# A change to a kernel

A Trainium2 kernel in Tile for eight cores. Each change is traced through the code before it is run; then its result is given, and at the end why.

## The reference

~~~python
import jax, jax.numpy as jnp
from jax import lax
import numpy as np
D_MODEL = 1024
BATCH = 1
SEQ = 1024
DEPTH = 1
N_Q_HEADS = 8
N_KV_HEADS = 2
HEAD_DIM = 64
Q_GROUP = N_Q_HEADS // N_KV_HEADS
ATT_WIDTH = N_Q_HEADS * HEAD_DIM
KV_WIDTH = N_KV_HEADS * HEAD_DIM
WINDOW = 128
ATT_BLOCK = 128
SGU_WIDTH = D_MODEL // 2
SGU_GROUPS = 8
SGU_GROUP_DIM = SGU_WIDTH // SGU_GROUPS
SGU_CHUNK = 128
N_BRANCHES = 2
IN_WIDTH = ATT_WIDTH + 2 * KV_WIDTH + 2 * SGU_WIDTH + N_BRANCHES * D_MODEL
D_FF = 256 * ((8 * D_MODEL // 3 + 255) // 256)
CONV_WIDTH = 3
NORM_EPS = 1e-6
NEG_INF = -1e30
kernel_name = "hybrid_gated_swa_sgu_convffn"
def rmsnorm(x, gain):
    xf = x.astype(jnp.float32)
    y = xf * lax.rsqrt(jnp.mean(xf * xf, axis=-1, keepdims=True) + NORM_EPS)
    return (y * gain.astype(jnp.float32)).astype(x.dtype)
def alibi_slopes():
    return jnp.exp2(-8.0 * (jnp.arange(N_Q_HEADS, dtype=jnp.float32) + 1.0) / N_Q_HEADS)
def sliding_window_attention(q, k, v, q_gain, k_gain, sinks):
    B, S, _ = q.shape
    nb = S // ATT_BLOCK
    q = rmsnorm(q.reshape(B, S, N_Q_HEADS, HEAD_DIM), q_gain)
    k = rmsnorm(k.reshape(B, S, N_KV_HEADS, HEAD_DIM), k_gain)
    v = v.reshape(B, S, N_KV_HEADS, HEAD_DIM)
    qb = q.reshape(B, nb, ATT_BLOCK, N_KV_HEADS, Q_GROUP, HEAD_DIM)
    def band(t):
        tp = jnp.pad(t, ((0, 0), (ATT_BLOCK, 0), (0, 0), (0, 0)))
        tp = tp.reshape(B, nb + 1, ATT_BLOCK, N_KV_HEADS, HEAD_DIM)
        return jnp.concatenate([tp[:, :-1], tp[:, 1:]], axis=2)
    kb, vb = band(k), band(v)
    scores = jnp.einsum('bnqhgd,bnkhd->bnhgqk', qb, kb,
                        preferred_element_type=jnp.float32) * (HEAD_DIM ** -0.5)
    qi = jnp.arange(ATT_BLOCK)[:, None]
    kj = jnp.arange(2 * ATT_BLOCK)[None, :]
    dist = qi + ATT_BLOCK - kj
    key_pos = jnp.arange(nb)[:, None] * ATT_BLOCK - ATT_BLOCK + kj
    valid = ((dist >= 0) & (dist < WINDOW))[None] & (key_pos >= 0)[:, None, :]
    slopes = alibi_slopes().reshape(N_KV_HEADS, Q_GROUP)
    alibi = -slopes[:, :, None, None] * dist.astype(jnp.float32)[None, None]
    scores = jnp.where(valid[None, :, None, None], scores + alibi[None, None], NEG_INF)
    sink = jnp.broadcast_to(
        sinks.astype(jnp.float32).reshape(1, 1, N_KV_HEADS, Q_GROUP, 1, 1),
        scores.shape[:-1] + (1,))
    probs = jax.nn.softmax(jnp.concatenate([scores, sink], axis=-1), axis=-1)[..., :-1]
    out = jnp.einsum('bnhgqk,bnkhd->bnqhgd', probs.astype(v.dtype), vb)
    return out.reshape(B, S, ATT_WIDTH)
def chunked_spatial_gating(u, v, sgu_gain, w_s, b_s):
    B, S, _ = u.shape
    nc = S // SGU_CHUNK
    u = jax.nn.gelu(u)
    v = rmsnorm(jax.nn.gelu(v), sgu_gain)
    vc = v.reshape(B, nc, SGU_CHUNK, SGU_GROUPS, SGU_GROUP_DIM)
    causal = jnp.tril(jnp.ones((SGU_CHUNK, SGU_CHUNK), dtype=bool))
    w = jnp.where(causal[None], w_s, 0)
    mixed = jnp.einsum('gij,bcjgd->bcigd', w, vc) + b_s.T[:, :, None]
    return u * mixed.reshape(B, S, SGU_WIDTH)
def conv_gated_mlp(h, w_up, conv_w, conv_b, w_down):
    S = h.shape[1]
    z = h @ w_up
    zp = jnp.pad(z, ((0, 0), (CONV_WIDTH - 1, 0), (0, 0)))
    zc = conv_b
    for tap in range(CONV_WIDTH):
        zc = zc + conv_w[tap] * zp[:, tap:tap + S]
    gate, val = jnp.split(zc, 2, axis=-1)
    return (jax.nn.silu(gate) * val) @ w_down
def setup_float32(seed: int = 0) -> dict:
    key = jax.random.key(0)
    ks = jax.random.split(key, 20)
    f32 = jnp.float32
    def nrm(k, shape, scale):
        return jax.random.normal(k, shape, f32) * scale
    return {
        "x": nrm(ks[0], (BATCH, SEQ, D_MODEL), 1.0),
        "mix_norm": 1.0 + nrm(ks[1], (DEPTH, D_MODEL), 0.05),
        "w_in": nrm(ks[2], (DEPTH, D_MODEL, IN_WIDTH), D_MODEL ** -0.5),
        "q_norm": 1.0 + nrm(ks[3], (DEPTH, HEAD_DIM), 0.05),
        "k_norm": 1.0 + nrm(ks[4], (DEPTH, HEAD_DIM), 0.05),
        "sinks": nrm(ks[5], (DEPTH, N_Q_HEADS), 0.5),
        "sgu_norm": 1.0 + nrm(ks[6], (DEPTH, SGU_WIDTH), 0.05),
        "w_s": nrm(ks[7], (DEPTH, SGU_GROUPS, SGU_CHUNK, SGU_CHUNK), SGU_CHUNK ** -0.5),
        "b_s": 1.0 + nrm(ks[8], (DEPTH, SGU_GROUPS, SGU_CHUNK), 0.1),
        "w_oa": nrm(ks[9], (DEPTH, ATT_WIDTH, D_MODEL), ATT_WIDTH ** -0.5),
        "w_ob": nrm(ks[10], (DEPTH, SGU_WIDTH, D_MODEL), SGU_WIDTH ** -0.5),
        "w_out": nrm(ks[11], (DEPTH, D_MODEL, D_MODEL), D_MODEL ** -0.5),
        "ffn_norm": 1.0 + nrm(ks[12], (DEPTH, D_MODEL), 0.05),
        "w_up": nrm(ks[13], (DEPTH, D_MODEL, 2 * D_FF), D_MODEL ** -0.5),
        "conv_w": nrm(ks[14], (DEPTH, CONV_WIDTH, 2 * D_FF), CONV_WIDTH ** -0.5),
        "conv_b": nrm(ks[15], (DEPTH, 2 * D_FF), 0.02),
        "w_down": nrm(ks[16], (DEPTH, D_FF, D_MODEL), D_FF ** -0.5),
    }
def reference_float32(x, mix_norm, w_in, q_norm, k_norm, sinks, sgu_norm, w_s, b_s,
              w_oa, w_ob, w_out, ffn_norm, w_up, conv_w, conv_b, w_down):
    splits = (ATT_WIDTH,
              ATT_WIDTH + KV_WIDTH,
              ATT_WIDTH + 2 * KV_WIDTH,
              ATT_WIDTH + 2 * KV_WIDTH + SGU_WIDTH,
              ATT_WIDTH + 2 * KV_WIDTH + 2 * SGU_WIDTH,
              ATT_WIDTH + 2 * KV_WIDTH + 2 * SGU_WIDTH + D_MODEL)
    for l in range(DEPTH):
        h = rmsnorm(x, mix_norm[l])
        proj = h @ w_in[l]
        q, k, v, su, sv, g_a, g_b = jnp.split(proj, splits, axis=-1)
        y_att = sliding_window_attention(q, k, v, q_norm[l], k_norm[l], sinks[l])
        y_sgu = chunked_spatial_gating(su, sv, sgu_norm[l], w_s[l], b_s[l])
        merged = (jax.nn.sigmoid(g_a) * (y_att @ w_oa[l])
                  + jax.nn.sigmoid(g_b) * (y_sgu @ w_ob[l]))
        x = x + merged @ w_out[l]
        x = x + conv_gated_mlp(rmsnorm(x, ffn_norm[l]), w_up[l], conv_w[l], conv_b[l], w_down[l])
    return x
_drawn_inputs = setup_float32
def setup_float32(seed=0):
    import zlib
    import numpy as np
    out = dict(_drawn_inputs(seed))
    spreads = {}
    factors = {'q_norm': 7.881, 'k_norm': 8.0, 'sinks': 200.0, 'sgu_norm': 4.398, 'conv_b': 4.12}
    for name, (base, spread) in spreads.items():
        noise = np.random.default_rng([zlib.crc32(name.encode()), seed]).standard_normal(out[name].shape)
        drawn = base * np.exp(spread * noise) if base else spread * noise
        out[name] = __import__('jax').numpy.asarray(drawn.astype(out[name].dtype))
    for name, factor in factors.items():
        out[name] = (out[name] * factor).astype(out[name].dtype)
    return out
def setup_inputs():
    return {k: jnp.asarray(v).astype(jnp.bfloat16) for k, v in setup_float32(0).items()}
def reference(**inputs):
    out = reference_float32(**{k: v.astype(jnp.float32) for k, v in inputs.items()})
    return jax.tree.map(lambda v: v.astype(jnp.bfloat16), out)
~~~

## The kernel

This version passes the check below. Lines that stand in the diff are not repeated here, as marked.

~~~python
import numpy as np
import ml_dtypes
from concourse import bass, mybir
from concourse.kernels.custom_comms.operand import get_peer_info
from concourse.libnrt import ArmIdentity
G = [list(range(8))]
ARMS = [ArmIdentity(k, n=128) for k in range(128)]
PA = {a.logical: a.pa for a in ARMS}
BF = mybir.dt.bfloat16
F32 = mybir.dt.float32
A = mybir.AluOpType
AF = mybir.ActivationFunctionType
# ... lines 13 to 18 stand in the diff
    shape[dim] = n
    return ap.broadcast_to(shape)
def input_shard_spec():
    return {}
def _consts():
    bf = ml_dtypes.bfloat16
    i = np.arange(128)
    m_own = (i[:, None] <= i[None, :]).astype(np.float32)
    big = np.concatenate([np.eye(128), m_own, 1.0 - m_own], 1)
    slopes = 2.0 ** -(np.arange(8) + 1.0)
    feat = np.zeros((8, 128, 22))
    for c in range(8):
        for b in range(2):
            for h in range(4):
                s = slopes[c % 2 * 4 + h]
                feat[c, :, (b * 4 + h) * 2] = -s * (b * 128 + i)
                feat[c, :, (b * 4 + h) * 2 + 1] = s
        for b in range(3):
            feat[c, :, 16 + b * 2] = 1.0
            feat[c, :, 17 + b * 2] = -1e30 if c < 2 and b == 0 else i + (b - 1) * 128.0
    mask = (i[None, :] <= i[:, None]).astype(np.int32)
    ind = np.zeros((4, 2, 128))
    for g in range(4):
        ind[g, g // 2, (g % 2) * 64:(g % 2) * 64 + 64] = 1.0
    return big.astype(bf), feat.reshape(1024, 22).astype(bf), mask, ind.reshape(4, 256).astype(bf)
def kernel(tc, ins, outs):
    nc = tc.nc
    out = outs[0]
    big_h, feat_h, mask_h, ind_h = _consts()
    big_d = nc.inline_tensor(big_h, name="c_big")
    feat_d = nc.inline_tensor(feat_h, name="c_feat")
    mask_d = nc.inline_tensor(mask_h, name="c_mask")
    ind_d = nc.inline_tensor(ind_h, name="c_ind")
    x = ins["x"][0]
    w_in = ins["w_in"][0].rearrange("(a p) f -> p a f", p=128)
    w_oa = ins["w_oa"][0].rearrange("(a p) f -> p a f", p=128)
    w_ob = ins["w_ob"][0].rearrange("(a p) f -> p a f", p=128)
# ... lines 56 to 67 stand in the diff
    SYNC = mybir.DependencyInfo(mybir.DependencyClass.Sync, mybir.DependencyReason.SCHED_ONLY)
    with tc.sbuf_pool(name="sb", bufs=1) as sb, tc.sbuf_pool(name="wp", bufs=22) as wp, \
            tc.psum_pool(name="ps", bufs=8) as ps:
# ... lines 71 to 80 stand in the diff
        def ld_cols(src, off, dyn=None):
            t = wtile([128, 8, 256])
            sl = bass.ds(dyn + off, 256) if dyn is not None else slice(off, off + 256)
            for k in range(2):
# ... lines 85 to 90 stand in the diff
        nc.scalar.dma_start(out=big[:], in_=big_d[:, :])
        ident = big[:, 0:128]
# ... lines 93 to 103 stand in the diff
        mask = sb.tile([128, 128], mybir.dt.int32, name="mask")
# ... lines 105 to 113 stand in the diff
        nc.sync.dma_start(out=snk[:], in_=bc(ins["sinks"][:, bass.ds(half * 4, 4)], 0, 128))
        ld(xs[0][:], x[bass.ds(prv * 128, 128), :])
        win["sv"] = ld_cols(w_in, 1280, half * 256)
        wsr = sb.tile([128, 4, 128], BF, name="wsr")
        ld(wsr[:], ins["w_s"][0][bass.ds(half * 4, 4)].rearrange("g i j -> i g j"))
        sgg = sb.tile([128, 256], BF, name="sgg")
        nc.sync.dma_start(out=sgg[:], in_=bc(ins["sgu_norm"][:, bass.ds(half * 256, 256)], 0, 128))
# ... lines 121 to 129 stand in the diff
            t = wtile([128, 4, 512])
            for k, hs in enumerate((half, other)):
                ld(t[:, k * 2:k * 2 + 2, :], src[:, bass.ds(hs * 2, 2), bass.ds(half * 512, 512)])
            wab.append(t)
        wo = []
        for n in range(2):
            t = wtile([128, 4, 512])
            for k in range(2):
                ld(t[:, k * 2:k * 2 + 2, :], w_o[:, bass.ds(half * 4 + k * 2, 2), n * 512:(n + 1) * 512])
# ... lines 139 to 159 stand in the diff
        for j in range(6):
            k0, k1 = j * 2, min(j * 2 + 2, NFF)
            t = wtile([128, 2, 1024])
            for k in range(k0, k1):
                ld(t[:, k - k0:k - k0 + 1, :], w_dn[:, bass.ds(half * NFF + k, 1), :])
                wd[k] = t[:, k - k0, :]
        gsr = sb.tile([128, 2], F32, name="gsr")
        yl = sb.tile([128, 2, 2, 256], BF, name="yl")
        yr = sb.tile([128, 2, 2, 256], BF, name="yr")
        xr = sb.tile([128, 2, 512], BF, name="xr")
        hr = sb.tile([128, 8, 128], BF, name="hr")
        hal = sb.tile([128, 2, 16], BF, name="hal")
        dr = sb.tile([128, 2, 512], BF, name="dr")
        evs = [sb.tile([128, 8, b - a], BF, name=f"ev{i}") for i, (a, b) in enumerate(CH)]
# ... lines 174 to 179 stand in the diff
                n *= d
            nc.gpsimd.tensor_scalar(dst, src, eps, None, A.add)
            nc.gpsimd.tensor_tensor(dst, dst, nhalf[:, 0:n], A.pow)
        with tc.collective(replica_groups=G,
                           shared_outs=[gsr[:], yr[:, 0], yr[:, 1], xr[:, 0], xr[:, 1], hr[:], hal[:, 0], hal[:, 1], dr[:, 0], dr[:, 1]]
                           + [e[:] for e in evs],
                           sems=10 + len(CH)) as cc, \
                tc.manual_schedule(engines={E.PE, E.Activation, E.DVE, E.Pool, E.SP}):
            s_gs, s_ya, s_ys, s_x0, s_x1, s_h0, s_ho, s_hp, s_d0, s_d1 = cc.sems[0:10]
            s_o = cc.sems[10:]
            def send(arm, to, dst, src, sem):
                info = get_peer_info(arm.pa, PA[to])
                cc.remote_dma(dst, src, remote_sem=sem, pid=info.peer_pid,
                              routing_id=info.peer_routing_id, dma_engine_mask=info.peer_dma_mask)
            def inc(src, dst):
                return bin(get_peer_info(PA[src], PA[dst]).peer_dma_mask).count("1")
            def pair_send(dst, src, sem):
                for arm in tc.SwitchCoreId(n=128, engines=[E.Pool]):
                    send(arm, arm.logical ^ 1, dst, src, sem)
            hx = sb.tile([128, 8, 3, 128], BF, name="hx")
            pv = sb.tile([128, 104], F32, name="pv")
            xns = {}
            def stats(b):
                xt = xs[b]
                sq = sb.tile([128, 1024], BF, name="scr", tag="scr", bufs=2)
# ... lines 205 to 217 stand in the diff
                for hh in range(2):
                    pt = bank(BF, 512)
                    for a in range(4):
                        c = hh * 4 + a
                        nc.tensor.transpose(pt[:, a * 128:(a + 1) * 128], xn[:, c * 128:(c + 1) * 128], ident)
                    if hh == 0:
                        nc.vector.tensor_tensor(hx[:, 0:4, b, :], pt[:].rearrange("p (a t) -> p a t", a=4),
                                                bc(pv[:, 0:4].unsqueeze(2), 2, 128), A.mult)
# ... lines 226 to 231 stand in the diff
            stats(1)
            stats(2)
            normed(1)
# ... lines 235 to 271 stand in the diff
            kss = sb.tile([128, 3], F32, name="kss")
# ... lines 273 to 282 stand in the diff
                    nc.tensor.matmul(SV[:, b * 256:(b + 1) * 256], hx[:, k, 1 + b, :], win["sv"][:, k, :], start=k == 0, stop=k == 7)
            qT = sb.tile([66, 8, 128], BF, name="qT")
            for g in range(2):
                qTp = bank(BF, 512)
                for hh in range(4):
                    nc.tensor.transpose(qTp[0:66, hh * 128:(hh + 1) * 128], qa[:, g * 4 + hh, :], ident)
                nc.scalar.activation(qT[:, g * 4:g * 4 + 4, :].rearrange("p h t -> p (h t)"), qTp[0:66, :], AF.Identity, scale=qsc[:])
            kTp = bank(BF, 384)
            for j in range(3):
                nc.tensor.transpose(kTp[0:66, j * 128:(j + 1) * 128], ka[:, j, :], ident)
            kT = sb.tile([66, 3, 128], BF, name="kT")
            nc.scalar.copy(kT[:].rearrange("p j t -> p (j t)"), kTp[0:66, :])
            wT = sb.tile([128, 4, 128], BF, name="wT")
            wTp = bank(BF, 512)
            for g in range(4):
                nc.tensor.transpose(wTp[:, g * 128:(g + 1) * 128], wsr[:, g, :], ident)
            nc.vector.tensor_tensor(wT[:], wTp[:].rearrange("p (g i) -> p g i", g=4), bc(m_own.unsqueeze(1), 1, 4), A.mult)
            tg = [sb.tile([128, 4, 256], F32, name=f"tg{s}") for s in range(2)]
            gps = {}
            def gates(s, c):
                gp = bank()
                for t in range(2):
                    for k in range(8):
                        nc.tensor.matmul(gp[:, t * 256:(t + 1) * 256], win["g", s, c][:, k, t * 128:(t + 1) * 128], hx[:, k, 1:3, :],
                                         start=k == 0, stop=k == 7)
                gps[s, c] = gp
            def gtanh(s, c):
                nc.scalar.activation(tg[s][:, c * 2:c * 2 + 2, :].rearrange("p c t -> p (c t)"), gps[s, c][:], AF.Tanh, scale=0.5)
            negm = sb.tile([128, 8], F32, name="negm")
            den = sb.tile([128, 8], F32, name="den")
            es = sb.tile([128, 8], F32, name="es")
            rec = sb.tile([128, 8], F32, name="rec")
            P = sb.tile([128, 8, 128], BF, name="P")
            sps = []
            for b in range(2):
                sp = bank()
                so = bank()
                sps.append((sp, so))
# ... lines 321 to 326 stand in the diff
                sp3 = sp[:].rearrange("p (h t) -> p h t", h=4)
# ... lines 328 to 340 stand in the diff
            gates(0, 0)
            gv = sb.tile([128, 2, 256], F32, name="gv")
            gss = sb.tile([128, 2], F32, name="gss")
            gsq = sb.tile([128, 2, 256], F32, name="scr", tag="scr", bufs=2)
            nc.scalar.activation(gv[:].rearrange("p b c -> p (b c)"), SV[:], AF.Gelu_apprx_tanh)
# ... lines 346 to 359 stand in the diff
            PT3 = PTp[:].rearrange("p (h t) -> p h t", h=8)
            for h in range(8):
                nc.tensor.transpose(PTp[:, h * 128:(h + 1) * 128], P[:, h, :], ident)
            for b in range(2):
# ... lines 364 to 371 stand in the diff
                    o = yp[par * 64:(par + 1) * 64, b * 256:(b + 1) * 256]
                    for j, pt in enumerate((PTv, PTo)):
                        nc.tensor.matmul(o, vb[:, b + j, :], pt[:, b * 4 + par:b * 4 + 4:2, :],
# ... lines 375 to 382 stand in the diff
            rstd(grs[:], grs[:], 512e-6)
            nc.gpsimd.tensor_scalar(grs[:], grs[:], 512.0 ** 0.5, None, A.mult)
            vn = sb.tile([128, 2, 256], BF, name="vn")
            for b in range(2):
                nc.vector.scalar_tensor_tensor(vn[:, b, :], gv[:, b, :], grs[:, b:b + 1], sgg[:], A.mult, A.mult)
            mp = bank()
            for t in range(2):
                nc.tensor.matmul(mp[:, t * 256:(t + 1) * 256], ind[:, t, :], bsp[:], start=t == 0, stop=False, skip_group_check=True)
            for t in range(2):
                for b in range(2):
                    for par in range(2):
                        g = t * 2 + par
                        nc.tensor.matmul(mp[par * 64:(par + 1) * 64, t * 256 + b * 128:t * 256 + (b + 1) * 128],
# ... lines 396 to 403 stand in the diff
                if not rem:
                    mm[s, c] = bank()
                yy = yr if rem else yl
                for t in range(2):
                    for k in range(2):
# ... lines 409 to 427 stand in the diff
                om = bank()
                for k in range(4):
                    nc.tensor.matmul(om[:], mT4[:, k, bass.ds(pother, 1), :], wo[n][:, k, :], start=k == 0, stop=k == 3)
                nc.scalar.copy(xsn[:, n], om[:])
                pair_send(xr[:, n], xsn[:, n], (s_x0, s_x1)[n])
            x2 = sb.tile([128, 1024], F32, name="x2")
            x2b = sb.tile([128, 1024], BF, name="x2b")
            s2 = sb.tile([128, 2], F32, name="s2")
            sq2 = sb.tile([128, 1024], BF, name="scr", tag="scr", bufs=2)
            ow = []
            for n in range(2):
                om = bank()
# ... lines 440 to 460 stand in the diff
                tp = bank()
                for t in range(4):
# ... lines 463 to 469 stand in the diff
            for arm in tc.SwitchCoreId(n=128, engines=[E.Pool]):
                L = arm.logical
                r = L % 8
                if r % 2 == 0:
                    send(arm, L + 1, hal[:, 1], hl[:], s_ho)
                    nc.gpsimd.tensor_copy(hal[:, 0], hl[:])
                elif r < 7:
                    send(arm, L + 1, hal[:, 1], hl[:], s_ho)
                    send(arm, L + 2, hal[:, 0], hl[:], s_hp)
                if r > 0:
                    cc.wait_inc(s_ho, inc(L - 1, L), acquire=[hal[:, 1]])
                if r > 1 and r % 2 == 1:
                    cc.wait_inc(s_hp, inc(L - 2, L), acquire=[hal[:, 0]])
# ... lines 483 to 488 stand in the diff
            zs = {}
            EARLY = 3
            def up_own(i):
# ... lines 492 to 498 stand in the diff
                        nc.tensor.matmul(zs[v, i][:, 0:132], wup_of[v, i][:, k, :], H[:, k, 0:132], start=k == 0, stop=k == 7)
            def up(i):
                for v in range(2):
                    zs[v, i] = bank()
                    for k in range(8):
                        nc.tensor.matmul(zs[v, i][:, 0:260], wup_of[v, i][:, k, :], H[:, k, :], start=k == 0, stop=k == 7)
            def conv(i):
                cv = []
                for v in range(2):
                    z = zs[v, i][:, 0:260].rearrange("p (s t) -> p s t", s=2)
                    c = 16 + v * NFF + i
                    t0 = sb.tile([128, 2, 128], F32, name=f"t0{v}", tag=f"t0{v}", bufs=3)
                    nc.scalar.activation(t0[:], z[:, :, 2:130], AF.Identity, bias=pv[:, c + 6 * NFF:c + 6 * NFF + 1],
                                         scale=pv[:, c + 4 * NFF:c + 4 * NFF + 1])
                    nc.vector.scalar_tensor_tensor(t0[:], z[:, :, 1:129], pv[:, c + 2 * NFF:c + 2 * NFF + 1], t0[:], A.mult, A.add)
                    nc.vector.scalar_tensor_tensor(t0[:], z[:, :, 0:128], pv[:, c:c + 1], t0[:], A.mult, A.add)
                    cv.append(t0)
                return cv
# ... lines 517 to 523 stand in the diff
            for i in range(NFF):
                if i < EARLY:
                    up_rest(i)
                else:
                    up(i)
                cv = conv(i)
                if prev is not None:
                    glu(i - 1, prev)
                prev = cv
            glu(NFF - 1, prev)
            dsn = sb.tile([128, 2, 512], BF, name="dsn")
            ob = [bank(), bank()]
            for n in range(2):
                for k in range(NFF - 1):
                    nc.tensor.matmul(ob[n][:], gT[:, 0, k, :], wd[k][:, n * 512:(n + 1) * 512], start=k == 0, stop=False)
            for n in range(2):
                nc.tensor.matmul(ob[n][:], gT[:, 0, NFF - 1, :], wd[NFF - 1][:, n * 512:(n + 1) * 512], start=False, stop=True)
                nc.scalar.copy(dsn[:, n], ob[n][:])
                pair_send(dr[:, n], dsn[:, n], (s_d0, s_d1)[n])
            for n in range(2):
                cc.wait_inc((s_d0, s_d1)[n], 16, acquire=[dr[:, n]])
                nc.vector.tensor_tensor(x2[:, n * 512:(n + 1) * 512], x2[:, n * 512:(n + 1) * 512], dr[:, n], A.add)
            for ci, (a, b) in enumerate(CH):
                o = bank(F32, b - a)
                for k in range(NFF):
                    nc.tensor.matmul(o[:], gT[:, 1, k, :], wd[k][:, a:b], start=k == 0, stop=k == NFF - 1)
                yt = sb.tile([128, b - a], BF, name=f"yt{ci}")
                nc.vector.tensor_tensor(yt[:], o[:], x2[:, a:b], A.add)
                for arm in tc.SwitchCoreId(n=128, engines=[E.Pool, E.SP]):
                    L = arm.logical
                    r = L % 8
                    send(arm, L - r, evs[ci][:, r, :], yt[:], s_o[ci])
                    if r == 0:
                        cc.wait_inc(s_o[ci], sum(inc(L + j, L) for j in range(8)), acquire=[evs[ci][:]])
                        nc.sync.dma_start(out=out[0].rearrange("(r p) f -> p r f", r=8)[:, :, a:b], in_=evs[ci][:])
~~~

## The check

Each version is built for the chip and then run in the instruction-level simulator with its race detector on. The run must end, and the outputs must be finite and agree with the reference within bounds. A version can fail by a data race, a semaphore race, a deadlock, NaN or inf, wrong values, a read of memory that it has not written, or a refusal by the build. The simulator fills memory that was never written with NaN and refuses most reads of bytes that still belong to an earlier tile. Tile gives a tile its slot at its first write; tiles of one tag take their slots in the order in which the code first writes them, while other ready work may be reordered; a deadlock over slots is found when the kernel is built.

## Change 1, to the kernel above

~~~diff
--- before.py
+++ after.py
@@ -13,6 +13,7 @@
 AX = mybir.AxisListType
 NFF = 11
 LIM = 4
+NWARM = 12
 CH = [(0, 256), (256, 512), (512, 768), (768, 1024)]
 def bc(ap, dim, n):
     shape = list(ap.shape)
@@ -56,12 +57,6 @@
     w_o = ins["w_out"][0].rearrange("(a p) f -> p a f", p=128)
     w_up = ins["w_up"][0].rearrange("(a p) f -> p a f", p=128)
     w_dn = ins["w_down"][0].rearrange("(a p) f -> p a f", p=128)
-    pid = nc.sync.partition_id()
-    half = pid % 2
-    other = (half + 1) % 2
-    pair0 = (pid + 8 - half) % 8
-    pair1 = (pair0 + 1) % 8
-    prv = (pair0 + 7) % 8
     phalf = nc.tensor.partition_id() % 2
     pother = (phalf + 1) % 2
     E = mybir.EngineType
@@ -71,10 +66,10 @@
         def bank(dt=F32, n=512):
             return ps.tile([128, n], dt, name="bank", tag="bank")
         loads = []
-        def ld(out, in_):
+        def ld(out, in_, lim=LIM):
             i = nc.sync.dma_start(out=out, in_=in_)
-            if len(loads) >= LIM:
-                tc.add_manual_dep(i.ins, loads[-LIM].ins.name, SYNC, reason="bounded queue")
+            if len(loads) >= lim:
+                tc.add_manual_dep(i.ins, loads[-lim].ins.name, SYNC, reason="bounded queue")
             loads.append(i)
         def wtile(shape):
             return wp.tile(shape, BF, name="wchunk", tag="wchunk")
@@ -85,6 +80,14 @@
                 ld(t[:, k * 4:(k + 1) * 4, :], src[:, k * 4:(k + 1) * 4, sl])
             return t
         xs = [sb.tile([128, 1024], BF, name=f"x{b}") for b in range(3)]
+        win = {}
+        win["kv"] = ld_cols(w_in, 512)
+        pid = nc.sync.partition_id()
+        half = pid % 2
+        pair0 = (pid + 8 - half) % 8
+        pair1 = (pair0 + 1) % 8
+        prv = (pair0 + 7) % 8
+        other = (half + 1) % 2
         ld(xs[1][:], x[bass.ds(pair0 * 128, 128), :])
         ld(xs[2][:], x[bass.ds(pair1 * 128, 128), :])
         big = sb.tile([128, 384], BF, name="big")
@@ -93,11 +96,11 @@
         m_own = big[:, 128:256]
         m_prev = big[:, 256:384]
         prm0 = sb.tile([16, 128], BF, name="prm0")
-        prm = sb.tile([88, 128], BF, name="prm")
+        prm = sb.tile([NFF, 8, 128], BF, name="prm")
         nc.scalar.dma_start(out=prm0[0:8, :], in_=ins["mix_norm"][0].rearrange("(a f) -> a f", f=128))
         nc.scalar.dma_start(out=prm0[8:16, :], in_=ins["ffn_norm"][0].rearrange("(a f) -> a f", f=128))
-        cw = ins["conv_w"][0].rearrange("t (v h f) -> t v h f", v=2, h=2)
-        cb = ins["conv_b"][0].rearrange("(v h f) -> v h f", v=2, h=2)
+        cw = ins["conv_w"][0].rearrange("t (v h i f) -> (t v) h i f", v=2, h=2, f=128)
+        cb = ins["conv_b"][0].rearrange("(v h i f) -> v h i f", v=2, h=2, f=128)
         gqk = sb.tile([64, 2], BF, name="gqk")
         nc.scalar.dma_start(out=gqk[:, 0:1], in_=ins["q_norm"][0].rearrange("(d o) -> d o", o=1))
         nc.scalar.dma_start(out=gqk[:, 1:2], in_=ins["k_norm"][0].rearrange("(d o) -> d o", o=1))
@@ -105,9 +108,7 @@
         nc.scalar.dma_start(out=mask[:], in_=mask_d[:, :])
         ind = sb.tile([4, 2, 128], BF, name="ind")
         nc.scalar.dma_start(out=ind[:], in_=ind_d[:, :].rearrange("g (t c) -> g t c", t=2))
-        win = {}
         win["q"] = ld_cols(w_in, 0, half * 256)
-        win["kv"] = ld_cols(w_in, 512)
         feat = sb.tile([128, 22], BF, name="feat")
         nc.sync.dma_start(out=feat[:], in_=feat_d[bass.ds(pid * 128, 128), :])
         snk = sb.tile([128, 4], BF, name="snk")
@@ -121,9 +122,8 @@
         bsp = sb.tile([4, 2, 128], BF, name="bsp")
         for b in range(2):
             nc.sync.dma_start(out=bsp[:, b, :], in_=ins["b_s"][0][bass.ds(half * 4, 4), :])
-        win["g", 0, 0] = ld_cols(w_in, 1792, half * 512)
         win["su"] = ld_cols(w_in, 768, half * 256)
-        for s, c in ((0, 1), (1, 0), (1, 1)):
+        for s, c in ((0, 0), (0, 1), (1, 0), (1, 1)):
             win["g", s, c] = ld_cols(w_in, 1792 + s * 1024 + c * 256, half * 512)
         wab = []
         for src in (w_oa, w_ob):
@@ -139,21 +139,16 @@
             wo.append(t)
         xo = sb.tile([128, 1024], BF, name="xo")
         ld(xo[:], x[bass.ds(pid * 128, 128), :])
-        for t in range(3):
-            for v in range(2):
-                nc.sync.dma_start(out=prm[(t * 2 + v) * NFF:(t * 2 + v + 1) * NFF, :],
-                                  in_=cw[t, v][bass.ds(half, 1)].rearrange("o (i f) -> (o i) f", f=128))
-        for v in range(2):
-            nc.sync.dma_start(out=prm[(6 + v) * NFF:(7 + v) * NFF, :],
-                              in_=cb[v][bass.ds(half, 1)].rearrange("o (i f) -> (o i) f", f=128))
+        nc.sync.dma_start(out=prm[:, 0:6, :], in_=cw[:, bass.ds(half, 1)].rearrange("g o i f -> (o i) g f"))
+        nc.sync.dma_start(out=prm[:, 6:8, :], in_=cb[:, bass.ds(half, 1)].rearrange("g o i f -> (o i) g f"))
         wup_of = {}
         for j in range(6):
             nt = min(2, NFF - j * 2)
             for v in range(2):
                 t = wtile([128, 8, 256])
                 off = v * 2816 + j * 256
-                for k in range(2):
-                    ld(t[:, k * 4:k * 4 + 4, 0:128 * nt], w_up[:, k * 4:k * 4 + 4, bass.ds(half * 1408 + off, 128 * nt)])
+                for k in range(4):
+                    ld(t[:, k * 2:k * 2 + 2, 0:128 * nt], w_up[:, k * 2:k * 2 + 2, bass.ds(half * 1408 + off, 128 * nt)])
                 for i in range(nt):
                     wup_of[v, j * 2 + i] = t[:, :, i * 128:(i + 1) * 128]
         wd = {}
@@ -174,6 +169,11 @@
         nc.gpsimd.memset(hal[:], 0.0)
         nhalf = sb.tile([128, 8], F32, name="nhalf")
         nc.gpsimd.memset(nhalf[:], -0.5)
+        epsc = sb.tile([128, 2], F32, name="epsc")
+        nc.gpsimd.memset(epsc[:], 1e-6)
+        def lnexp(dst, src, scale, bias):
+            nc.scalar.activation(dst, src, AF.Ln, scale=scale, bias=bias)
+            nc.scalar.activation(dst, dst, AF.Exp, scale=-0.5)
         def rstd(dst, src, eps):
             n = 1
             for d in list(dst.shape)[1:]:
@@ -205,13 +205,13 @@
                 ss = sb.tile([128, 2], F32, name=f"ss{b}")
                 nc.scalar.activation(sq[:, 0:512], xt[:, 0:512], AF.Square, accum_out=ss[:, 0:1])
                 nc.vector.scalar_tensor_tensor(sq[:, 512:1024], xt[:, 512:1024], 1.0, xt[:, 512:1024], A.mult, A.mult, accum_out=ss[:, 1:2])
+                nc.vector.tensor_scalar(ss[:, 1:2], ss[:, 1:2], 1.0 / 1024, 1e-6, A.mult, A.add)
                 r = sb.tile([128, 1], F32, name=f"r{b}")
-                nc.gpsimd.tensor_tensor(r[:], ss[:, 0:1], ss[:, 1:2], A.add)
-                rstd(r[:], r[:], 1024e-6)
+                lnexp(r[:], ss[:, 0:1], 1.0 / 1024, ss[:, 1:2])
                 xns[b] = r
             def normed(b):
                 xn = sb.tile([128, 1024], BF, name="xn", tag="xn", bufs=2)
-                nc.vector.tensor_scalar(xn[:], xs[b][:], xns[b][:], 32.0, A.mult, A.mult)
+                nc.vector.tensor_scalar(xn[:], xs[b][:], xns[b][:], None, A.mult)
                 xns[b] = xn
             def transp(b):
                 xn = xns[b]
@@ -226,6 +226,12 @@
                     else:
                         for a in range(4):
                             nc.scalar.activation(hx[:, 4 + a, b, :], pt[:, a * 128:(a + 1) * 128], AF.Identity, scale=pv[:, 4 + a:5 + a])
+            nc.scalar.preload_act_table_set("natural_log_exp_and_others")
+            wz = sb.tile([128, 512], BF, name="wz")
+            nc.gpsimd.memset(wz[:], 0.0)
+            wb = bank()
+            for i in range(NWARM):
+                nc.tensor.matmul(wb[:], wz[:, 0:128], wz[:], start=True, stop=True)
             pT = bank(BF, 128)
             nc.tensor.transpose(pT[:, 0:16], prm0[:], ident[0:16, 0:16])
             nc.vector.tensor_copy(pv[:, 0:16], pT[:, 0:16])
@@ -235,37 +241,40 @@
             normed(2)
             transp(1)
             transp(2)
-            QQ = bank()
-            for b in range(2):
-                for k in range(8):
-                    nc.tensor.matmul(QQ[:, b * 256:(b + 1) * 256], hx[:, k, 1 + b, :], win["q"][:, k, :], start=k == 0, stop=k == 7)
-            q4 = QQ[:].rearrange("p (h d) -> p h d", h=8)
             KV = bank()
             wkv = win["kv"][:].rearrange("p k (c h d) -> p k c h d", c=2, h=2)
             def kv(b):
                 for k in range(8):
                     nc.tensor.matmul(KV[:, b * 128:(b + 1) * 128], hx[:, k, b, :], wkv[:, k, :, bass.ds(phalf, 1), :], start=k == 0, stop=k == 7)
+            kv(1)
+            kv(2)
             stats(0)
             normed(0)
+            QQ = bank()
+            for b in range(2):
+                for k in range(8):
+                    nc.tensor.matmul(QQ[:, b * 256:(b + 1) * 256], hx[:, k, 1 + b, :], win["q"][:, k, :], start=k == 0, stop=k == 7)
+            q4 = QQ[:].rearrange("p (h d) -> p h d", h=8)
             qsq = sb.tile([128, 8, 64], F32, name="scr", tag="scr", bufs=2)
             qss = sb.tile([128, 8], F32, name="qss")
-            nc.scalar.activation(qsq[:], q4, AF.Square)
             transp(0)
-            kv(1)
-            kv(2)
             kv(0)
-            nc.vector.tensor_reduce(qss[:], qsq[:], AX.X, A.add)
-            qrs = sb.tile([128, 8], F32, name="qrs")
-            rstd(qrs[:], qss[:], 64e-6)
             qa = sb.tile([128, 8, 66], BF, name="qa")
             ka = sb.tile([128, 3, 66], BF, name="ka")
             nc.gpsimd.tensor_copy(qa[:, :, 64:66], feat[:, 0:16].rearrange("p (h e) -> p h e", h=8))
             nc.gpsimd.tensor_copy(ka[:, :, 64:66], feat[:, 16:22].rearrange("p (c e) -> p c e", c=3))
             qsc = sb.tile([66, 1], F32, name="qsc")
             nc.gpsimd.memset(qsc[:], 1.0)
-            nc.vector.scalar_tensor_tensor(qsc[0:64, :], gqk[:, 0:1], 8.0, gqk[:, 1:2], A.mult, A.mult)
+            nc.gpsimd.tensor_tensor(qsc[0:64, :], gqk[:, 0:1], gqk[:, 1:2], A.mult)
+            nc.gpsimd.tensor_scalar(qsc[0:64, :], qsc[0:64, :], 0.125, None, A.mult)
             snf = sb.tile([128, 4], F32, name="snf")
+            nsn = sb.tile([128, 4], F32, name="nsn")
             nc.gpsimd.tensor_copy(snf[:], snk[:])
+            nc.gpsimd.tensor_scalar(nsn[:], snk[:], -1.0, None, A.mult)
+            nc.scalar.activation(qsq[:], q4, AF.Square)
+            nc.vector.tensor_reduce(qss[:], qsq[:], AX.X, A.add)
+            qrs = sb.tile([128, 8], F32, name="qrs")
+            lnexp(qrs[:], qss[:], 1.0 / 64, epsc[:, 0:1])
             nc.vector.tensor_tensor(qa[:, :, 0:64], q4, bc(qrs[:].unsqueeze(2), 2, 64), A.mult)
             kv4 = KV[:, 0:384].rearrange("p (j c d) -> p j c d", j=3, c=2)
             ksq = sb.tile([128, 3, 64], F32, name="scr", tag="scr", bufs=2)
@@ -273,10 +282,10 @@
             nc.scalar.activation(ksq[:], kv4[:, :, 0, :], AF.Square)
             nc.vector.tensor_reduce(kss[:], ksq[:], AX.X, A.add)
             krs = sb.tile([128, 3], F32, name="krs")
-            rstd(krs[:], kss[:], 64e-6)
+            lnexp(krs[:], kss[:], 1.0 / 64, epsc[:, 0:1])
+            nc.vector.tensor_tensor(ka[:, :, 0:64], kv4[:, :, 0, :], bc(krs[:].unsqueeze(2), 2, 64), A.mult)
             vb = sb.tile([128, 3, 64], BF, name="vb")
             nc.scalar.copy(vb[:], kv4[:, :, 1, :])
-            nc.vector.tensor_tensor(ka[:, :, 0:64], kv4[:, :, 0, :], bc(krs[:].unsqueeze(2), 2, 64), A.mult)
             SV = bank()
             for b in range(2):
                 for k in range(8):
@@ -321,6 +330,11 @@
                 for hh in range(4):
                     nc.tensor.matmul(sp[:, hh * 128:(hh + 1) * 128], qT[:, b * 4 + hh, :], kT[:, b, :], start=True, stop=True)
                     nc.tensor.matmul(so[:, hh * 128:(hh + 1) * 128], qT[:, b * 4 + hh, :], kT[:, b + 1, :], start=True, stop=True)
+            UT = bank()
+            for t in range(2):
+                for k in range(8):
+                    nc.tensor.matmul(UT[:, t * 256:(t + 1) * 256], win["su"][:, k, t * 128:(t + 1) * 128], hx[:, k, 1:3, :],
+                                     start=k == 0, stop=k == 7)
             for b in range(2):
                 sp, so = sps[b]
                 hs = slice(b * 4, b * 4 + 4)
@@ -328,13 +342,14 @@
                 nc.vector.copy_predicated(sp3, bc(mask[:].unsqueeze(1), 1, 4), so[:].rearrange("p (h t) -> p h t", h=4))
                 mx = sb.tile([128, 4], F32, name=f"mx{b}")
                 nc.vector.tensor_reduce(mx[:], sp3, AX.X, A.max)
-                nc.vector.tensor_tensor(mx[:], mx[:], snf[:], A.max)
-                nc.vector.tensor_scalar(negm[:, hs], mx[:], -1.0, None, A.mult)
-                nc.vector.tensor_tensor(es[:, hs], snf[:], mx[:], A.subtract)
+                nc.vector.scalar_tensor_tensor(negm[:, hs], mx[:], -1.0, nsn[:], A.mult, A.min)
+                nc.vector.tensor_tensor(es[:, hs], snf[:], negm[:, hs], A.add)
                 for hh in range(4):
                     h = b * 4 + hh
                     nc.scalar.activation(P[:, h, :], sp[:, hh * 128:(hh + 1) * 128], AF.Exp, bias=negm[:, h:h + 1], accum_out=den[:, h:h + 1])
                 nc.scalar.activation(es[:, hs], es[:, hs], AF.Exp)
+            for b in range(2):
+                hs = slice(b * 4, b * 4 + 4)
                 nc.vector.tensor_tensor(den[:, hs], den[:, hs], es[:, hs], A.add)
                 nc.vector.reciprocal(rec[:, hs], den[:, hs])
                 nc.vector.tensor_tensor(P[:, hs, :], P[:, hs, :], bc(rec[:, hs].unsqueeze(2), 2, 128), A.mult)
@@ -346,14 +361,11 @@
             for b in range(2):
                 nc.scalar.activation(gsq[:, b, :], gv[:, b, :], AF.Square, accum_out=gss[:, b:b + 1])
             pair_send(gsr[:], gss[:], s_gs)
-            UT = bank()
-            for t in range(2):
-                for k in range(8):
-                    nc.tensor.matmul(UT[:, t * 256:(t + 1) * 256], win["su"][:, k, t * 128:(t + 1) * 128], hx[:, k, 1:3, :],
-                                     start=k == 0, stop=k == 7)
             uT = sb.tile([128, 512], BF, name="uT")
             nc.scalar.activation(uT[:], UT[:], AF.Gelu_apprx_tanh)
             gtanh(0, 0)
+            gates(0, 1)
+            gtanh(0, 1)
             PTp = bank(BF, 1024)
             PTo = sb.tile([128, 8, 128], BF, name="PTo")
             PTv = sb.tile([128, 8, 128], BF, name="PTv")
@@ -364,8 +376,8 @@
                 hs = slice(b * 4, b * 4 + 4)
                 nc.vector.tensor_tensor(PTo[:, hs], PT3[:, hs], bc(m_own.unsqueeze(1), 1, 4), A.mult)
                 nc.vector.tensor_tensor(PTv[:, hs], PT3[:, hs], bc(m_prev.unsqueeze(1), 1, 4), A.mult)
-            gates(0, 1)
-            gtanh(0, 1)
+            gates(1, 0)
+            gtanh(1, 0)
             yp = bank()
             for b in range(2):
                 for par in range(2):
@@ -375,8 +387,8 @@
                                          start=j == 0, stop=j == 1, skip_group_check=True)
             nc.vector.tensor_copy(yl[:, 0].rearrange("p t (b i) -> p b t i", b=2), yp[:].rearrange("p (b t i) -> p b t i", b=2, t=2))
             pair_send(yr[:, 0], yl[:, 0], s_ya)
-            gates(1, 0)
-            gtanh(1, 0)
+            gates(1, 1)
+            gtanh(1, 1)
             cc.wait_inc(s_gs, 16, acquire=[gsr[:]])
             grs = sb.tile([128, 2], F32, name="grs")
             nc.gpsimd.tensor_tensor(grs[:], gss[:], gsr[:], A.add)
@@ -396,8 +408,6 @@
                                          vn[:, b, g * 64:(g + 1) * 64], wT[:, g, :], start=False, stop=True, skip_group_check=True)
             nc.vector.tensor_tensor(yl[:, 1].rearrange("p t i -> p (t i)"), mp[:], uT[:], A.mult)
             pair_send(yr[:, 1], yl[:, 1], s_ys)
-            gates(1, 1)
-            gtanh(1, 1)
             mT = sb.tile([128, 4, 256], BF, name="mT")
             mm = {}
             def merge(s, c, rem):
@@ -409,19 +419,24 @@
                         nc.tensor.matmul(mm[s, c][:, t * 256:(t + 1) * 256],
                                          wab[s][:, rem * 2 + k, (c * 2 + t) * 128:(c * 2 + t + 1) * 128], yy[:, s, k, :],
                                          start=(not rem) and t == 0 and k == 0, stop=rem == 1 and k == 1, skip_group_check=True)
-            for s in range(2):
-                for c in range(2):
-                    merge(s, c, 0)
+            zz = {}
+            def gated(s, c):
+                z = sb.tile([128, 512], F32, name="mz", tag="mz", bufs=4)
+                nc.vector.scalar_tensor_tensor(z[:], tg[s][:, c * 2:c * 2 + 2, :].rearrange("p c t -> p (c t)"), 1.0, mm[s, c][:], A.add, A.mult)
+                zz[s, c] = z
+            for c in range(2):
+                merge(0, c, 0)
             cc.wait_inc(s_ya, 16, acquire=[yr[:, 0]])
+            for c in range(2):
+                merge(0, c, 1)
+                gated(0, c)
+            for c in range(2):
+                merge(1, c, 0)
             cc.wait_inc(s_ys, 16, acquire=[yr[:, 1]])
             for c in range(2):
-                part = []
-                for s in range(2):
-                    merge(s, c, 1)
-                    z = sb.tile([128, 512], F32, name="mz", tag="mz", bufs=3)
-                    nc.vector.scalar_tensor_tensor(z[:], tg[s][:, c * 2:c * 2 + 2, :].rearrange("p c t -> p (c t)"), 1.0, mm[s, c][:], A.add, A.mult)
-                    part.append(z)
-                nc.vector.tensor_tensor(mT[:, c * 2:c * 2 + 2, :].rearrange("p c t -> p (c t)"), part[0][:], part[1][:], A.add)
+                merge(1, c, 1)
+                gated(1, c)
+                nc.vector.tensor_tensor(mT[:, c * 2:c * 2 + 2, :].rearrange("p c t -> p (c t)"), zz[0, c][:], zz[1, c][:], A.add)
             mT4 = mT[:].rearrange("p k (b t) -> p k b t", b=2)
             xsn = sb.tile([128, 2, 512], BF, name="xsn")
             for n in range(2):
@@ -440,21 +455,27 @@
                 for k in range(4):
                     nc.tensor.matmul(om[:], mT4[:, k, bass.ds(phalf, 1), :], wo[n][:, k, :], start=k == 0, stop=k == 3)
                 ow.append(om)
+            nc.scalar.preload_act_table_set("abs_reciprocal_sqrt_and_small")
             cT = bank(BF, 128)
-            nc.tensor.transpose(cT[:, 0:88], prm[:], ident[0:88, 0:88])
+            for g in range(8):
+                nc.tensor.transpose(cT[:, g * 12:g * 12 + NFF], prm[:, g, :], ident[0:NFF, 0:NFF])
             nc.scalar.copy(pv[:, 16:104], cT[:, 0:88])
             for n in range(2):
                 sl = slice(n * 512, (n + 1) * 512)
                 cc.wait_inc((s_x0, s_x1)[n], 16, acquire=[xr[:, n]])
                 nc.vector.scalar_tensor_tensor(x2[:, sl], xr[:, n], 0.5, xo[:, sl], A.mult, A.add)
+            for n in range(2):
+                sl = slice(n * 512, (n + 1) * 512)
                 nc.vector.scalar_tensor_tensor(x2[:, sl], ow[n][:], 0.5, x2[:, sl], A.mult, A.add)
                 nc.scalar.activation(sq2[:, sl], x2[:, sl], AF.Square, accum_out=s2[:, n:n + 1])
+                if n == 0:
+                    nc.gpsimd.tensor_scalar(s2[:, 0:1], s2[:, 0:1], 1.0 / 1024, 1e-6, A.mult, A.add)
                 nc.vector.tensor_copy(x2b[:, sl], x2[:, sl])
             r2 = sb.tile([128, 1], F32, name="r2")
-            nc.gpsimd.tensor_tensor(r2[:], s2[:, 0:1], s2[:, 1:2], A.add)
-            rstd(r2[:], r2[:], 1024e-6)
+            nc.scalar.activation(r2[:], s2[:, 1:2], AF.Abs_reciprocal_sqrt, scale=1.0 / 1024, bias=s2[:, 0:1])
+            nc.scalar.preload_act_table_set("silu_and_others")
             dg = sb.tile([128, 128], BF, name="dg")
-            nc.vector.tensor_scalar(dg[:], ident, r2[:], 32.0, A.mult, A.mult)
+            nc.vector.tensor_scalar(dg[:], ident, r2[:], None, A.mult)
             H = sb.tile([128, 8, 260], BF, name="H")
             hs_ = sb.tile([128, 8, 128], BF, name="hsend")
             for n in range(2):
@@ -463,7 +484,6 @@
                     nc.tensor.matmul(tp[:, t * 128:(t + 1) * 128], x2b[:, (n * 4 + t) * 128:(n * 4 + t + 1) * 128], dg[:], start=True, stop=True)
                 nc.vector.tensor_tensor(hs_[:, n * 4:n * 4 + 4, :], tp[:].rearrange("p (a t) -> p a t", a=4),
                                         bc(pv[:, 8 + n * 4:12 + n * 4].unsqueeze(2), 2, 128), A.mult)
-                nc.scalar.copy(H[:, n * 4:n * 4 + 4, 132:260], hs_[:, n * 4:n * 4 + 4, :])
             pair_send(hr[:], hs_[:], s_h0)
             hl = sb.tile([128, 16], BF, name="hl")
             nc.gpsimd.tensor_copy(hl[:].rearrange("p (a t) -> p a t", a=8), hs_[:, :, 126:128])
@@ -483,6 +503,7 @@
             cc.wait_inc(s_h0, 16, acquire=[hr[:]])
             for s in range(2):
                 nc.vector.tensor_copy(H[:, :, s * 130:s * 130 + 2], hal[:, s].rearrange("p (a t) -> p a t", a=8))
+            nc.vector.tensor_copy(H[:, :, 132:260], hs_[:])
             nc.vector.tensor_copy(H[:, 0:4, 2:130], hr[:, 0:4, :])
             nc.scalar.copy(H[:, 4:8, 2:130], hr[:, 4:8, :])
             gT = sb.tile([128, 2, NFF, 128], BF, name="gT")
@@ -492,7 +513,7 @@
                 for v in range(2):
                     zs[v, i] = bank()
                     for k in range(8):
-                        nc.tensor.matmul(zs[v, i][:, 132:260], wup_of[v, i][:, k, :], H[:, k, 132:260], start=k == 0, stop=k == 7)
+                        nc.tensor.matmul(zs[v, i][:, 132:260], wup_of[v, i][:, k, :], hs_[:, k, :], start=k == 0, stop=k == 7)
             def up_rest(i):
                 for v in range(2):
                     for k in range(8):
@@ -517,7 +538,7 @@
             def glu(i, cv):
                 sg = sb.tile([128, 2, 128], F32, name="sg", tag="sg", bufs=2)
                 nc.scalar.activation(sg[:], cv[0][:], AF.Silu)
-                nc.vector.tensor_tensor(gT[:, :, i, :], sg[:], cv[1][:], A.mult)
+                nc.gpsimd.tensor_tensor(gT[:, :, i, :], sg[:], cv[1][:], A.mult)
             for i in range(EARLY):
                 up_own(i)
             prev = None
~~~

### Trace

1. The diff in order.
   - `NWARM = 12` is added, the `pid` block moves below the first `ld_cols`, and `ld` gains `lim`.
   - `win["kv"]` loads first. The `wchunk` order becomes kv, q, sv, su, four g.
   - `prm` goes from `[88,128]` to `[11,8,128]`, and eight small loads become two. `w_up` loads go from 2 to 4 pieces.
   - `epsc` and `lnexp` are new. They replace `rstd` in `stats`, for q and for k, and factors 32 and 8 change.
   - Table preloads, `wz` and a warm-up bank are added.
   - KV matmuls move ahead of QQ, and the qsq work moves later.
   - `nsn` and the softmax rewrite. UT moves up and `gates`/`gtanh` shift earlier.
   - `gated`/`zz` with `mz` at 4 slots, and the merge order.
   - `cT` takes eight transposes. `r2` uses `Abs_reciprocal_sqrt`.
   - The `H` own half is copied later, and `up_own` reads `hs_`. `glu` multiplies on Pool.

2. Loads. Does any slot reuse block for ever? The `wchunk` tiles number 8 for `win`, 2 for `wab`, 2 for `wo`, 12 for `wup`, 6 for `wd`, so 30 against 22 slots. Tiles 23 to 30 take the slots of kv, q, sv, su and the four g tiles. Their last readers are the kv, QQ, SV, UT and gates matmuls, none of which needs tile 23 or later. No cycle there. `half` and `prv` are defined before `ld(xs[1]...)`, and `other` before the `wab` loop.

3. The `prm` loads. 2·D_FF = 5632 = 2·2·11·128, so `i` = 11. Strides of t (5632) and v (2816) merge into `(t v)` of 6. `cw[:, ds(half,1)]` becomes `[11,6,128]`, matching `prm[:, 0:6, :]`; `cb` gives `[11,2,128]` for `prm[:, 6:8, :]`. Every byte of `prm` is written, with partition i holding group g's chunk i.

4. Norm scale. `stats` makes `ss[:,1:2]` = ss1/1024 + 1e-6, then `Ln(ss0/1024 + that)` and `Exp(-0.5·)`. That is 1/rms, so dropping 32 is right. For q and k, each of `qrs` and `krs` is 8 times the earlier value, so 64 in the product; `qsc` goes from 8 to 0.125, which is 8/64. `epsc` is memset before either use. The inputs to Ln are positive.

5. Softmax. `negm` = min(-mx, -snk) = -max(mx, snk). `es` = snf + negm, as before. `den` is read only in the second b loop, after the exps with `accum_out` for its columns. `nsn` is written on Pool from `snk` before use.

6. Banks. Can eight slots jam? At `gates(0,1)` live banks are four score banks, SV, UT, gp(0,0) and gp(0,1): eight. `PTp` waits for a release. Score banks end with the exps on ScalarE, which need only score matmuls already issued and VectorE work, so slots come free. The warm-up bank has no reader, and its matmuls read `wz` after the memset. KV's three groups run one after another, so a `start` in the bank never lands within an open group. `merge` keeps `start` on t == 0, k == 0 of the first pass only, as earlier; with `mz` at 4, all four `z` fit.

7. `up_own` now reads `hs_[:, k, :]`, which both n halves write before. `H[:, :, 132:260]` is written from `hs_` before `up(i)` reads the whole row. The `glu` on Pool reads `sg` and `cv[1]`, both SBUF, so the rule that GpSimd cannot touch PSUM is kept.

8. The conv parameters. The writing lines are
   `nc.tensor.transpose(cT[:, g * 12:g * 12 + NFF], prm[:, g, :], ident[0:NFF, 0:NFF])`
   and the reading line, unchanged, is
   `nc.scalar.copy(pv[:, 16:104], cT[:, 0:88])`.
   Run by hand: g=0 writes columns 0..10, g=1 writes 12..22, g=4 writes 48..58, g=7 writes 84..94. Each start is 24·g bytes, aligned to 4. Columns 11, 23, 35, 47, 59, 71 and 83 are named by no output. The copy reads 0..87 as one run, so it takes all seven, and it stops inside g=7 after four columns (84..87), leaving 88..94 unread.

9. Does anything else fill those columns? `cT` is a fresh tile of tag `bank`, and the only writes under its name are these transposes. The bank's slot served earlier score, gate or merge tiles, so the gap holds an earlier tile's bytes, never written under `cT`. The Trainium skill's PSUM page says a 2-byte transpose of odd count zeroes the half-word after its last element on the chip; if the simulator models that as a write, column 11 becomes 0 instead of foreign.

10. What follows in that other case? `conv` uses `c = 16 + v * NFF + i`, stride 11, with offsets of 2, 4 and 6 times NFF. For v=1, i=0 it reads `pv` column 27, which is `cT` column 11: a gap. Column 28 then gets group 1's i=0 instead of i=1, and by g=7 the shift is seven. Taps and biases for all but group 0 are wrong, so the output cannot agree either way. The value range stays finite if the gaps are zeros.

11. Remaining places: `s2[:, 0:1]` is scaled on Pool after its accumulation and before `r2`; `r2` is 1/rms, so `dg` without 32 is right. Whether each preloaded table set carries every function between loads is outside the printed lines, and wrong tables would matter only beside step 8.

12. Forecast: the layout mismatch between stride-12 transposes and a dense 88-column copy is certain on every schedule. The first effect met is the ScalarE read of column 11 of `cT`, which the tile has not written and whose bank belonged to an earlier tile. Wrong convolution parameters come second, should the gap count as written.

Verdict before the run: it reads memory that it has not written, or goes out of bounds (chance of passing: 3 in 100).

### Result

The version gave wrong values.

~~~text
AssertionError: relative error 4.986378e-01 > 2e-2
assert 0.4986377512878351 < 0.02
~~~

## Trying a fix

Steps 8 and 10 found it: the relative error 4.986378e-01 against 2e-2 fits the dense copy of `cT[:, 0:88]` from groups placed at `g * 12`, giving `conv` wrong taps and biases. The copy must skip each group's twelfth column, keeping the 4-byte-aligned starts.

~~~diff
--- before.py
+++ after.py
@@ -460,5 +460,6 @@
             for g in range(8):
                 nc.tensor.transpose(cT[:, g * 12:g * 12 + NFF], prm[:, g, :], ident[0:NFF, 0:NFF])
-            nc.scalar.copy(pv[:, 16:104], cT[:, 0:88])
+            nc.scalar.copy(pv[:, 16:104].rearrange("p (g i) -> p g i", g=8),
+                           cT[:, 0:96].rearrange("p (g i) -> p g i", g=8)[:, :, 0:NFF])
             for n in range(2):
                 sl = slice(n * 512, (n + 1) * 512)
~~~

Eight groups of 11 columns are read at stride 12 and land at stride 11, 88 in all, so `pv` column 16 + 11g + i holds group g, chunk i, as `conv` expects. No tile grows and the last column read is 94. The strided view is an ordinary operand. The remaining risk is a second numerical fault that the first one hid, perhaps in the table-set changes; the norm factors recount correctly. Chance of passing: 90 in 100.

The patched version passed the check.

The run confirms that the compacted read cures the fault: `pv` again holds eight dense groups of 11, which the unchanged `conv` expects. No order is added, no overlap is given up, and the two wide `prm` loads and the 4-byte-aligned transposes stay. A wider `pv` with `conv` indexing at stride 12 could serve instead. Packing the transposes at stride 11 could not: each odd group would start 22·g bytes in, off a 4-byte boundary, where a transpose of 2-byte elements does not put every element at its own address. The pass does not show how the gap columns are filled, and the patched version was not run on a chip.

## Why change 1 failed

The deciding rule is index arithmetic in the code: the copy and the reader of a packed layout must each read at the stride at which their own source was written. In the passing kernel a single transpose of `[88,128]` gave exactly the dense layout that `conv` indexes. A chip would be harmed too, since the same wrong columns are read there; not run.

The gap columns did not stop the run. That the simulator, too, zeroes the half-word after an odd count is likely, but neither run shows it.

The trace in hindsight. Steps 8 and 10 reached the real cause. Step 12 went wrong by ranking "the ScalarE read of column 11" first as an unwritten read. Step 9 had already cited the PSUM page's rule for an odd-count transpose of 2-byte elements, and step 12 set it aside. All seven gaps that the copy reads (11, 23, ..., 83) directly follow an 11-wide output, so by that rule each gets a zero; the next transpose starts at 12(g+1) and does not touch it. With the gaps filled, what remains is finite wrong parameters, so wrong values.

Step 9's phrase "the gap holds an earlier tile's bytes" contradicts that rule. Step 10's example is sound: column 27 of `pv` is `cT` column 11.

Step 1's "KV matmuls move ahead of QQ" is true only of `kv(1)` and `kv(2)`; `kv(0)` still follows the `QQ` matmuls in the code. Step 6's sentence "Score banks end with the exps on ScalarE" is true only of the `sp` banks; the `so` banks end with `copy_predicated` on VectorE, which does not change its conclusion. The patched version passed with nothing else altered, so the check found no other fault in the change.

To carry over. When a packed layout gains padding, recompute every reader's stride and the total copied. For odd-count 2-byte PE transposes into PSUM, apply the zeroed half-word rule before calling the padding unwritten.
